# A change to a kernel

A Trainium2 kernel in Tile. Each change is traced through the code before it is run; then its result is given, and at the end why.

## The inputs

From the reference program:

~~~python
D_MODEL = 1024
BATCH = 1
SEQ = 256
DEPTH = 1
GRID_W = 64
CTX_LEN = 256
RET_HEADS = 8
RET_QK_DIM = 64
RET_V_DIM = 128
RET_QK_WIDTH = RET_HEADS * RET_QK_DIM
RET_V_WIDTH = RET_HEADS * RET_V_DIM
CHUNK = 128
ROPE_BASE = 10000.0
FOURIER_GROUPS = 4
FOURIER_GROUP_DIM = 128
FOURIER_WIDTH = FOURIER_GROUPS * FOURIER_GROUP_DIM
Q_OFF = 0
K_OFF = Q_OFF + RET_QK_WIDTH
V_OFF = K_OFF + RET_QK_WIDTH
G_OFF = V_OFF + RET_V_WIDTH
F_OFF = G_OFF + RET_V_WIDTH
IN_COLS = F_OFF + FOURIER_WIDTH
N_BRANCHES = 2
FFN_DIM = 2816
CONV_W = 3
N_MOD = 6
EPS = 1e-6
CHUNK_2 = 64
RMS_EPS = 1e-6
RW_HEADS = 8
RW_HEAD_DIM = 64
RW_WIDTH = RW_HEADS * RW_HEAD_DIM
RW_DECAY_LORA = 64
RW_AAA_LORA = 64
RW_GATE_LORA = 128
RW_GN_EPS = 64e-5
ML_HEADS = 4
ML_HEAD_DIM = 128
ML_WIDTH = ML_HEADS * ML_HEAD_DIM
ML_CONV = 4
ML_NORM_EPS = 1e-5
N_BRANCH = 2
PEER_HEADS = 8
PEER_KEYS = 128
PEER_EXPERTS = PEER_KEYS * PEER_KEYS
PEER_QDIM = 256
PEER_HALF = PEER_QDIM // 2
PEER_TOPK = 16
def setup_inputs(seed=0):
    out = dict(first_inputs(seed))
    for name, value in second_inputs(seed + 1).items():
        if name != "x":
            out[name + "_2"] = value
    return out
def setup_inputs(seed=0):
    import zlib
    import numpy as np
    out = dict(_drawn_inputs(seed))
    spreads = {}
    factors = {'b_mod': 2.731,
     'b_branch_gate': 36.556,
     'conv_b': 6.423,
     'norm1_g_2': 2.767,
     'rw_a0_2': 3.164,
     'rw_k_k_2': 64.0,
     'rw_k_a_2': 4.749,
     'rw_gn_w_2': 41.584,
     'rw_gn_b_2': 41.92,
     'ml_conv_q_b_2': 59.304,
     'ml_conv_k_b_2': 63.312,
     'ml_b_i_2': 64.0,
     'ml_norm_w_2': 39.84,
     'gate_b_2': 7.488,
     'norm2_g_2': 25.536,
     'final_g_2': 7.718}
    for name, (base, spread) in spreads.items():
        noise = np.random.default_rng([zlib.crc32(name.encode()), seed]).standard_normal(out[name].shape)
        drawn = base * np.exp(spread * noise) if base else spread * noise
        out[name] = __import__('jax').numpy.asarray(drawn.astype(out[name].dtype))
    for name, factor in factors.items():
        out[name] = (out[name] * factor).astype(out[name].dtype)
    return out
~~~

## The kernel

This version passes the check below. Parts that the changes do not touch are left out, as marked.

~~~python
import math
from contextlib import ExitStack
import numpy as np
import concourse.bass as bass
import concourse.tile as tile
from concourse import mybir
from concourse._compat import with_exitstack
F32 = mybir.dt.float32
F32R = mybir.dt.float32r
BF16 = mybir.dt.bfloat16
U32 = mybir.dt.uint32
AF = mybir.ActivationFunctionType
ALU = mybir.AluOpType
AX = mybir.AxisListType
PSUM = bass.MemoryType.PSUM
P = 128
T = 256
D = 1024
KT = D // P
NB = T // P
RH = 8
FFN = 2816
NUP = 11
TOPK = 16
PH = 8
START = "ssssmqmfmqmxnlnnn" + "f" + "hssss" + "c" + "qfqfqf"
NUPS = (11, 11, 11, 11)
BESIDE = (("v", 1), ("o", 1), ("q", 1), ("k", 2), ("g0", 2), ("g1", 2), ("g2", 1), ("g3", 1))
EPS = 1e-6
def _blob(parts):
    cols, off, arrs = {}, 0, []
    for name, a in parts:
        a = np.asarray(a, np.float32)
        full = np.zeros((P, int(np.prod(a.shape[1:]))), np.float32)
        full[: a.shape[0]] = a.reshape(a.shape[0], -1)
        cols[name] = (off, a.shape)
        off += full.shape[1]
        arrs.append(full)
    return np.ascontiguousarray(np.concatenate(arrs, axis=1)), cols
def _consts1():
    p = np.arange(P)
    t = np.arange(T)
    inv = (np.float32(10000.0) ** (-np.arange(16, dtype=np.float32) / np.float32(16))).astype(np.float32)
    row = (t // 64).astype(np.float32)
    col = (t % 64).astype(np.float32)
    ang = np.concatenate([row[:, None] * inv, col[:, None] * inv], axis=-1).astype(np.float32)
    cos = np.cos(ang).astype(np.float32).T[p % 32]
    sin = np.sin(ang).astype(np.float32).T[p % 32]
    rot = np.zeros((P, P), np.float32)
    for m in range(P):
        if m % 64 < 32:
            rot[m + 32, m] = -1.0
        else:
            rot[m - 32, m] = 1.0
    al = 2 * np.pi * np.outer(t, t) / T
    dl = np.concatenate([np.cos(al)[:, :129], np.sin(al)[:, 1:128]], axis=1) / 16.0
    ad = 2 * np.pi * np.outer(p, p) / P
    dd = np.concatenate([np.cos(ad), -np.sin(ad), np.sin(ad)], axis=1) / math.sqrt(P)
    global _DFT
    _DFT = np.ascontiguousarray(np.concatenate([dl[:P], dl[P:], dd], axis=1).astype(np.float32))
    c = np.arange(384)[None, :] - 128 - p[:, None]
    return [
        ("rot", rot), ("cos", cos), ("sin", sin),
        ("toepa", np.maximum(c, 0)), ("toepb", np.maximum(-c, 0)),
        ("ip1", np.tile(t + 1, (P, 1))), ("rev", np.tile(T - t, (P, 1))),
    ]
def _consts2():
    p = np.arange(P)
    t = np.arange(T)
    same = (p[:, None] // 64) == (p[None, :] // 64)
# ... lines 71 to 88 left out
    return [
# ... lines 90 to 94 left out
        ("reset", np.tile((t % 64 != 0), (P, 1))),
        ("causal", p[:, None] <= p[None, :]),
    ]
def _cols(v):
    return np.asarray(v).reshape(-1, P).T
# ... lines 100 to 112 left out
def _vec2(i):
    g = lambda n: i[n + "_2"][0]
    parts = [
        ("n1g", _cols(g("norm1_g"))), ("mu", _cols(g("rw_mu"))), ("w0", _cols(g("rw_w0"))),
        ("a0", _cols(g("rw_a0"))), ("kk", _cols(g("rw_k_k"))), ("ka", _cols(g("rw_k_a"))),
        ("rk", _cols(g("rw_r_k").reshape(-1))), ("gnw", _cols(g("rw_gn_w"))), ("gnb", _cols(g("rw_gn_b"))),
        ("cqw", np.stack([_cols(g("ml_conv_q_w")[j]) for j in range(4)], axis=1)), ("cqb", _cols(g("ml_conv_q_b"))),
        ("ckw", np.stack([_cols(g("ml_conv_k_w")[j]) for j in range(4)], axis=1)), ("ckb", _cols(g("ml_conv_k_b"))),
        ("mnw", _cols(g("ml_norm_w"))), ("gb", _cols(g("gate_b"))), ("n2g", _cols(g("norm2_g"))),
        ("bi", g("ml_b_i").reshape(4, 1)), ("bf", g("ml_b_f").reshape(4, 1)),
    ]
    return parts
def _chunks(w, width=512):
    k, n = w.shape
    return np.ascontiguousarray(w.reshape(k // P, P, n // width, width).transpose(2, 1, 0, 3))
def _layout(i):
# ... lines 129 to 132 left out
    io = np.ascontiguousarray(np.stack([np.eye(P), np.ones((P, P)), np.ones((P, P)), np.tile(np.arange(P), (P, 1))], axis=1).astype(np.float32))
# ... lines 134 to 157 left out
    return a, (v1c, k1c), v2c
def pulls(work, n):
    def f():
        for _ in range(n):
            next(work, None)
    return f
class _Slots:
    def __init__(self, pool, classes):
        self.pool = pool
        self.classes = sorted(classes)
        self.free_ = {c: [f"s{c}_{i}" for i in range(n)] for c, n in classes}
        self.at = {}
    def __call__(self, shape, name, dt=F32):
        n = int(np.prod(shape[1:])) * 4
        c = next(c for c, _ in self.classes if c >= n)
        tag = self.free_[c].pop(0)
        t = self.pool.tile(shape, dt, tag=tag, name=name)
        self.at[name] = (c, tag)
        return t
    def free(self, *names):
        for n in names:
            c, tag = self.at.pop(n)
            self.free_[c].append(tag)
class _Builder:
    def __init__(self, tc, a, v1c, v2c, out, dbg):
        self.tc, self.nc, self.a, self.out, self.dbg = tc, tc.nc, a, out, dbg
        self.v1c, self.v2c = v1c, v2c
        self.busy = False
        self.ahead = []
    def dump(self, name, ap):
        if self.dbg is not None and name in self.dbg:
            self.nc.sync.dma_start(self.dbg[name], ap)
    def ps(self, name, dt=F32):
        return self.pp.tile([P, 512], dt, tag="b", name=name, bufs=4)
    def psd(self, name):
        return self.pp.tile([P, 512], F32, tag="d", name=name, bufs=4)
    def tmp(self, shape, name, dt=F32):
        n = int(np.prod(shape[1:]))
        tag, bufs = next(x[1:] for x in ((64, "t0", 8), (256, "t1", 6), (512, "t2", 4)) if x[0] >= n)
        return self.tp.tile(shape, dt, tag=tag, name=name, bufs=bufs)
    def split(self, src, h, l):
        self.nc.scalar.copy(h, src)
        self.nc.vector.tensor_sub(l, src, h.bitcast(F32))
    def weights(self, src, n=512, kts=2):
        nc = self.nc
        w = kts * n
        v = lambda t: t[:, :w].rearrange("p (k n) -> p k n", k=kts)
        wf = v(self.wp.tile([P, 1024], F32, tag="wf", name="wf", bufs=4))
        wh = v(self.wp.tile([P, 1024], F32R, tag="wh", name="wh", bufs=3))
        wl = v(self.wp.tile([P, 1024], F32R, tag="wl", name="wl", bufs=3))
        nc.sync.dma_start(wf, src)
        self.split(wf, wh, wl)
        return wh, wl
    def mm_b(self, ps, w, xs, k0, kts, c0, start, stop, n=P):
        nc, (xh, xl), (wh, wl) = self.nc, xs, w
        for k in range(kts):
            s, e = start and k == 0, stop and k == kts - 1
            p, q = wh[:, k, c0:c0 + n], wl[:, k, c0:c0 + n]
            nc.tensor.matmul(ps, p, xh[:, k0 + k, :], start=s, stop=False, skip_group_check=True)
            nc.tensor.matmul(ps, p, xl[:, k0 + k, :], start=False, stop=False, skip_group_check=True)
            nc.tensor.matmul(ps, q, xh[:, k0 + k, :], start=False, stop=e, skip_group_check=True)
    def mm_a(self, ps, w, xs, k0, kts, b, n, start, stop):
        nc, (xh, xl), (wh, wl) = self.nc, xs, w
        for k in range(kts):
            s, e = start and k == 0, stop and k == kts - 1
            x, y = xh[:, k0 + k, b * P:(b + 1) * P], xl[:, k0 + k, b * P:(b + 1) * P]
            nc.tensor.matmul(ps, x, wh[:, k, :n], start=s, stop=False)
            nc.tensor.matmul(ps, x, wl[:, k, :n], start=False, stop=False)
            nc.tensor.matmul(ps, y, wh[:, k, :n], start=False, stop=e)
    def lin(self, src, kts, n, bs=(), as_=(), beside=None):
        for _ in self.lin_units(src, kts, n, bs, as_, beside):
            pass
    def lin_units(self, src, kts, n, bs=(), as_=(), beside=None):
        pb = [[self.psd("psb").rearrange("p (a t) -> p a t", a=2) for _ in range(n // 256)] for _ in bs]
        pa = [[self.psd("psa") for _ in range(NB)] for _ in as_]
        st = min(1024 // n, kts)
        for k0 in range(0, kts, st):
            w = self.ahead.pop(0) if self.ahead else self.weights(src[:, k0:k0 + st], n, st)
            if beside is not None:
                beside()
            s, e = k0 == 0, k0 + st == kts
            for (x, _), pl in zip(bs, pb):
                for i in range(n // P):
                    self.mm_b(pl[i // 2][:, i % 2], w, x, k0, st, i * P, s and i % 2 == 0, e)
            for (x, _), pl in zip(as_, pa):
                for b in range(NB):
                    self.mm_a(pl[b][:, :n], w, x, k0, st, b, n, s, e)
            yield
        for (_, f), pl in zip(bs, pb):
            for i, ps in enumerate(pl):
                f(ps, 2 * i)
        for (_, f), pl in zip(as_, pa):
            for b, ps in enumerate(pl):
                f(ps[:, :n], b)
    def squares(self, xt, w=None, last=0, warm=False):
        nc = self.nc
        self.pss = self.ps("pss") if self.busy else self.psd("pss")
        for k in range(KT):
# ... lines 256 to 262 left out
            if k >= last:
                nc.tensor.matmul(self.pss[:, :T], self.ones, sq, start=k == last, stop=k == KT - 1)
            yield
    def rstd(self, xt, w=None, eps=None, sums=None):
        nc = self.nc
        if sums is None:
            sums = self.squares(xt, w, warm=w is not None)
        for _ in sums:
            pass
        ps = self.pss
        r = self.tmp([P, T], "rstd")
        nc.scalar.activation(r, ps[:, :T], AF.Sqrt, bias=self.eps if eps is None else eps, scale=1.0 / D)
        nc.vector.reciprocal(r, r)
        return r
    def norming(self, xt, r, mul, add, h, l):
        nc = self.nc
        for k in range(KT):
            t = self.tmp([P, T], "nt")
            nc.vector.scalar_tensor_tensor(t, xt[:, k], mul[:, k:k + 1], r, op0=ALU.mult, op1=ALU.mult)
            if add is None:
                self.split(t, h[:, k], l[:, k])
            else:
                s = add[:, k:k + 1]
                nc.scalar.activation(h[:, k], t, AF.Identity, bias=s)
                nc.vector.scalar_tensor_tensor(l[:, k], t, s, h[:, k].bitcast(F32), op0=ALU.add, op1=ALU.subtract)
            yield
    def normed(self, xt, r, mul, add):
        h, l = (self.hp.tile([P, KT, T], F32R, tag=i, name="hx" + i) for i in "hl")
        return (h, l), self.norming(xt, r, mul, add, h, l)
    def blob(self, src, cols, name, tag, width, queue=None):
        t = self.cp.tile([P, width], F32, tag=tag, name=name)
        (queue or self.nc.sync).dma_start(t[:, :src.shape[1]], src)
        def get(n):
            o, shp = cols[n]
            w = int(np.prod(shp[1:]))
            ap = t[:shp[0], o:o + w]
            if len(shp) == 3:
                ap = ap.rearrange("p (a b) -> p a b", a=shp[1])
            return ap
        return get
    def rope(self, dst, scale):
        nc = self.nc
        def consume(ps, n0):
            s = self.tmp([P, 2, T], "rs")
            nc.scalar.activation(s, ps, AF.Copy, scale=scale)
            pr = self.ps("psr").rearrange("p (a t) -> p a t", a=2)
            for i in range(2):
                nc.tensor.matmul(pr[:, i], self.C1("rot"), s[:, i], start=True, stop=True)
            u = self.tmp([P, 2, T], "ru")
            nc.vector.tensor_mul(u, pr, self.C1("sin")[:, None, :].to_broadcast([P, 2, T]))
            d = dst[:, n0:n0 + 2]
            nc.vector.tensor_mul(d, s, self.C1("cos")[:, None, :].to_broadcast([P, 2, T]))
            nc.vector.tensor_add(d, d, u)
        return consume
    def block1(self, xt):
        nc, tc, a, S = self.nc, self.tc, self.a, self.S
        V = self.V1
        xct = S([P, KT, T], "xct")
        ident, ones = self.ident, self.ones
        cp = self.cp
        cs = cp.tile([P, KT, 2], F32, name="cs")
        nc.scalar.activation(cs, V("cv"), AF.Silu)
        mod = cp.tile([P, 48], F32, name="mod")
        modc = cp.tile([P, 16], F32, name="modc")
        def mod_load(j, k0):
            wf = self.wp.tile([P, 1024], F32, tag="wf", name="wf", bufs=4).rearrange("p (k n) -> p k n", k=2)
            nc.sync.dma_start(wf, a["wmod"][j][:, k0:k0 + 2])
            return wf
        csh = cp.tile([P, KT, 2], F32R, name="csh")
        csl = cp.tile([P, KT, 2], F32R, name="csl")
# ... lines 333 to 377 left out
        m1 = cp.tile([P, 2, KT], F32, name="m1")
        def scales(j):
            js = slice(4 * j, 4 * j + 4)
            for i, m in enumerate((mod, modc)):
                nc.vector.scalar_tensor_tensor(m1[:, i, js], m[:, 8 + 4 * j:12 + 4 * j], 1.0, V("n1w")[:, js], op0=ALU.add, op1=ALU.mult)
# ... lines 383 to 385 left out
        lgp = cp.tile([P, 2, 4], F32, name="lgp")
        lgr = cp.tile([P, 2, 8], F32, name="lgr")
        for i, (p, d) in enumerate((("dfp", "dfr"), ("dbp", "dbr"))):
            nc.scalar.activation(lgp[:, i], V(p), AF.Exp)
            nc.scalar.activation(lgr[:, i], V(d), AF.Exp)
# ... lines 391 to 393 left out
        wctx = cp.tile([P, 2, 2, 8], F32, name="wctx")
# ... lines 395 to 398 left out
        self.fc = fc = cp.tile([P, KT], F32, name="fc")
        nc.vector.tensor_mul(fc, V("fnw"), V("fnw"))
        nc.scalar.activation(fc, fc, AF.Sqrt, bias=self.eps)
        pulls(first, 3)()
        nc.sync.dma_start(xt, a["xt"])
        r = self.rstd(xt)
        first = mod_first(2)
        pulls(first, 4)()
        scales(0)
        hc = tuple(S([P, KT, T], "hc" + i, F32R) for i in "hl")
        hx, soon = self.normed(xt, r, m1[:, 0], mod[:, 0:8])
        qt = S([P, 4, T], "qt")
        f = S([P, 2, 512], "f")
        def fcopy(ps, b):
            nc.scalar.copy(f[:, b], ps)
        gq = self.lin_units(a["win"][0], KT, 512, bs=[(hx, self.rope(qt, 0.125))])
        gf = self.lin_units(a["win"][6], KT, 512, as_=[(hx, fcopy)])
        second = mod_first(1), mod_first(3)
        work = {"s": soon, "m": second[0], "n": second[1], "q": gq, "f": gf}
        for i in START:
            if i == "x":
# ... lines 420 to 428 left out
            else:
                next(work[i], None)
        late = self.norming(xct, rc, m1[:, 1], modc[:, 0:8], *hc)
        kt = S([P, 4, T], "kt")
        kw = S([P, 2, 2, 512], "kw")
        def kctx(ps, b):
            ps = ps.rearrange("p (h d) -> p h d", h=8)
            for i in range(2):
                nc.vector.tensor_mul(kw[:, i, b].rearrange("p (h d) -> p h d", h=8), ps,
                                     wctx[:, i, b, :, None].to_broadcast([P, 8, 64]))
        units = iter(range(1000))
        def beside():
            n = next(units)
            if n < 12 or n % 2 == 0:
                next(rest, None)
        self.lin(a["win"][1], KT, 512, bs=[(hx, self.rope(kt, 1.0))], as_=[(hc, kctx)], beside=pulls(late, 2))
        S.free("xct")
        v = S([P, 2, D], "v")
        vc = S([P, 2, D], "vc")
        for j in range(2):
            def copy_to(dst, j=j):
                def f(ps, b):
                    nc.scalar.copy(dst[:, b, j * 512:(j + 1) * 512], ps)
                return f
            self.lin(a["win"][2 + j], KT, 512, as_=[(hc, copy_to(vc)), (hx, copy_to(v))], beside=beside)
        S.free("hch", "hcl")
        st = S([P, 2, 4, P], "st")
        for i in range(2):
# ... lines 457 to 461 left out
            nc.scalar.copy(st[:, i], ps)
        next(rest)
        S.free("kw", "vc")
        self.dump("qt", qt)
        self.dump("kt", kt)
        self.dump("st", st)
        stat = cp.tile([P, 2, RH, 2], F32, name="stat")
        o = S([P, 2, D], "o")
        for h in range(RH):
            rows = slice(64 * (h % 2), 64 * (h % 2) + 64)
            if h % 2 == 0:
                qd = self.tmp([P, 2, T], "qd")
                for i, n in enumerate(("ip1", "rev")):
                    nc.scalar.activation(qd[:, i], C(n), AF.Exp, scale=lgp[:, i, h // 2:h // 2 + 1])
                    nc.vector.tensor_mul(qd[:, i], qd[:, i], qt[:, h // 2])
# ... lines 477 to 479 left out
            nc.scalar.activation(e, e, AF.Exp)
            nc.vector.tensor_add(e[:, 128:256], e[:, 128:256], ident)
            ps = self.ps("pssc").rearrange("p (a t) -> p a t", a=2)
            pt = self.tmp([P, 2, T], "pt")
# ... lines 484 to 493 left out
            for b in range(2):
                bs = self.tmp([P, 6], "bs")
                nc.vector.bn_stats(bs, po[:, b * P:(b + 1) * P])
                nc.vector.bn_aggr(stat[:, b, h], bs)
            nc.scalar.copy(o[:, :, h * P:(h + 1) * P], po[:, :256].rearrange("p (b e) -> p b e", b=2))
        self.dump("o", o)
        gs = S([P, 2, D], "gs")
        for j in range(2):
            def silu(ps, b, j=j):
                nc.scalar.activation(gs[:, b, j * 512:(j + 1) * 512], ps, AF.Silu)
            self.lin(a["win"][4 + j], KT, 512, as_=[(hx, silu)], beside=beside)
        gr = S([P, KT, T], "gr")
        gf = S([P, KT, T], "gf")
        for j in range(4):
            def gates(ps, n0, j=j):
                for i in range(2):
                    n = 4 * j + n0 + i
                    nc.scalar.activation((gr if n < 8 else gf)[:, n % 8], ps[:, i], AF.Sigmoid, bias=V("bbg")[:, n:n + 1])
            self.lin(a["wbg"][j], KT, 512, bs=[(hx, gates)], beside=beside)
        foh = S([P, 4, T], "foh", F32R)
        fol = S([P, 4, T], "fol", F32R)
# ... lines 515 to 518 left out
        for g in range(4):
# ... lines 520 to 526 left out
            pz = self.ps("psz")
            for i, (w, x) in enumerate(((0, s[:, 0, :129]), (0, s[:, 1, :127]), (1, s[:, 0, 129:]), (2, s[:, 1, 127:254]))):
                o0, o1 = ((0, 129), (129, 256), (1, 128), (129, 256))[i]
                nc.tensor.matmul(pz[:, o0:o1], dd[:, w], x, start=i == 0, stop=i > 1, skip_group_check=True)
            self.split(pz[:, :T], foh[:, g], fol[:, g])
        S.free("f")
        S.free("v", "kt", "qt", "st")
        rs = cp.tile([P, 2, RH], F32, name="rs8")
        nc.scalar.activation(rs, stat[:, :, :, 1], AF.Sqrt, bias=self.eps)
        nc.vector.reciprocal(rs, rs)
        for b in range(2):
            for h in range(RH):
                hs = slice(h * P, (h + 1) * P)
                nc.vector.tensor_scalar(o[:, b, hs], o[:, b, hs], stat[:, b, h, 0:1], rs[:, b, h:h + 1],
                                        op0=ALU.subtract, op1=ALU.mult)
            nc.vector.tensor_mul(o[:, b], o[:, b], gs[:, b])
        roh, rol = (self.hp.tile([P, KT, T], F32R, tag=i, name="ro" + i) for i in "hl")
        for b in range(2):
            for q in range(2):
                pt = self.ps("pstr").rearrange("p (a t) -> p a t", a=4)
                for i in range(4):
                    nc.tensor.transpose(pt[:, i], o[:, b, (4 * q + i) * P:(4 * q + i + 1) * P], ident)
                self.split(pt, roh[:, 4 * q:4 * q + 4, b * P:(b + 1) * P], rol[:, 4 * q:4 * q + 4, b * P:(b + 1) * P])
        S.free("gs", "o")
        mh, ml = self.merge(beside, gr, gf, (a["wro"], KT, (roh, rol)), (a["wfo"], 4, (foh, fol)))
        S.free("foh", "fol", "gr", "gf")
        sums = self.squares(xt, last=3, warm=True)
        def half():
            yield beside()
            yield beside()
            for _ in range(2):
                for _ in range(2):
                    next(sums)
                yield beside()
        half = pulls(half(), 1)
        for j in range(2):
            def yout(ps, n0, j=j):
                for i in range(2):
                    n = 4 * j + n0 + i
                    nc.vector.scalar_tensor_tensor(xt[:, n], ps[:, i], mod[:, 16 + n:17 + n], xt[:, n], op0=ALU.mult, op1=ALU.add)
            self.lin(a["wo"][j], KT, 512, bs=[((mh, ml), yout)], beside=half if j else beside)
        S.free("mh", "ml")
        self.dump("x1", xt)
        for _ in rest:
            pass
        m2 = cp.tile([P, KT], F32, name="m2")
        nc.vector.scalar_tensor_tensor(m2, mod[:, 32:40], 1.0, V("n2w"), op0=ALU.add, op1=ALU.mult)
        r = self.rstd(xt, sums=sums)
        h2, soon = self.normed(xt, r, m2, mod[:, 24:32])
        cw, cb = V("cw"), V("cb")
        acc = [self.ps("acc").rearrange("p (a t) -> p a t", a=2) for _ in range(4)]
        def down(j, fh, fl):
            for k in range(2):
                w = self.weights(a["wdn"][j][:, k:k + 1], D, 1)
                for n in range(8):
                    self.mm_b(acc[n // 2][:, n % 2], w, (fh[:, k:k + 1], fl[:, k:k + 1]), 0, 1, n * P,
                              j == 0 and k == 0 and n % 2 == 0, j == NUP - 1 and k == 1)
            S.free("fh%d" % j, "fl%d" % j)
        late = []
        for j in range(NUP):
            act = {}
            def conv(ps, n0, j=j):
                cv = self.tmp([P, 2, T], "cv")
                for i in range(2):
                    n = (0 if n0 == 0 else 22) + 2 * j + i
                    nc.scalar.activation(cv[:, i], ps[:, i], AF.Identity, bias=cb[:, n:n + 1], scale=cw[:, 1, n:n + 1])
                    nc.vector.scalar_tensor_tensor(cv[:, i, 1:], ps[:, i, :T - 1], cw[:, 0, n:n + 1], cv[:, i, 1:], op0=ALU.mult, op1=ALU.add)
                    nc.vector.scalar_tensor_tensor(cv[:, i, :T - 1], ps[:, i, 1:], cw[:, 2, n:n + 1], cv[:, i, :T - 1], op0=ALU.mult, op1=ALU.add)
                act[n0] = cv
            self.lin(a["wup"][j], KT, 512, bs=[(h2, conv)], beside=None if j else pulls(soon, 2))
            nc.scalar.activation(act[0], act[0], AF.Gelu_apprx_tanh)
            nc.vector.tensor_mul(act[0], act[0], act[2])
# ... lines 599 to 609 left out
        self.dump("x2", xt)
    def merge(self, beside, gr, gf, one, two):
        nc, S = self.nc, self.S
        for j in range(2):
            def first(ps, n0, j=j):
                n = 4 * j + n0
                nc.vector.tensor_mul(gf[:, n:n + 2], ps, gf[:, n:n + 2])
            self.lin(two[0][j], two[1], 512, bs=[(two[2], first)], beside=beside)
        x = one[2]() if callable(one[2]) else one[2]
        mh = S([P, KT, T], "mh", F32R)
        ml = S([P, KT, T], "ml", F32R)
        for j in range(2):
            def second(ps, n0, j=j):
                n = 4 * j + n0
                nc.vector.tensor_mul(gr[:, n:n + 2], ps, gr[:, n:n + 2])
                nc.vector.tensor_add(gr[:, n:n + 2], gr[:, n:n + 2], gf[:, n:n + 2])
                self.split(gr[:, n:n + 2], mh[:, n:n + 2], ml[:, n:n + 2])
            self.lin(one[0][j], one[1], 512, bs=[(x, second)], beside=beside)
        return mh, ml
    def block2(self, xt, C, V):
        nc, tc, a, S = self.nc, self.tc, self.a, self.S
        gp, f = self.cp, self.V1("fnw")
        fn = gp.tile([P, KT], F32, name="fn")
        nc.vector.tensor_mul(fn, f, V("n1g"))
        hx, soon = self.normed(xt, self.rstd(xt, self.fc, self.eps2), fn, None)
        r = self.rstd(xt)
        pre = {}
        def early():
            for n in ("mq", "mk", "og"):
                pre[n] = S([P, 4, T], n)
            for n in ("gr", "gf"):
                pre[n] = S([P, KT, T], n)
        self.early, self.pre, self.yr = early, pre, None
        chain = self.chain(hx, soon, xt, r, C, V)
        next(chain)
        va = self.va = self.cp.tile([P, 2, 4, P + 1], F32, name="va")
        nc.vector.memset(va[:, :, :, P:], 1.0)
        gr, gf = pre["gr"], pre["gf"]
        def vcopy(ps, b):
            nc.scalar.copy(va[:, b, :, :P], ps.rearrange("p (h d) -> p h d", h=4))
        def osig(ps, n0):
            nc.scalar.activation(pre["og"][:, n0:n0 + 2], ps, AF.Sigmoid)
        def gates(j):
            def f(ps, n0):
                for i in range(2):
                    n = 4 * j + n0 + i
                    nc.scalar.activation((gr if n < 8 else gf)[:, n % 8], ps[:, i], AF.Sigmoid, bias=V("gb")[:, n:n + 1])
            return f
        lins = {
            "q": (a["wml"][0], [(hx, self.ml_conv(pre["mq"], "cqw", "cqb", None, V))], []),
            "k": (a["wml"][1], [(hx, self.ml_conv(pre["mk"], "ckw", "ckb", P ** -0.5, V))], []),
            "v": (a["wml"][2], [], [(hx, vcopy)]),
            "o": (a["wml"][3], [(hx, osig)], []),
        }
        for j in range(4):
            lins["g%d" % j] = (a["wg2"][j], [(hx, gates(j))], [])
        def mixing(which):
            for n, m in which:
                w, bs, as_ = lins[n]
                self.lin(w, KT, 512, bs=bs, as_=as_, beside=pulls(chain, m))
        mixing(BESIDE[:6])
        while self.yr is None:
            next(chain)
        def last():
            mixing(BESIDE[6:])
            for _ in chain:
                pass
            return self.ym
        mh, ml = self.merge(pulls(chain, 1), gf, gr, (a["pml"], 4, last), (a["prw"], 4, self.yr))
        S.free("yrh", "yrl", "ymh", "yml", "gr", "gf")
        sums = self.squares(xt, last=3, warm=True)
        half = iter([None] * 2 + [sums] * 2)
        def squares():
            s = next(half)
            if s is not None:
                next(s)
                next(s)
        for j in range(2):
            def yout(ps, n0, j=j):
                n = 4 * j + n0
                nc.vector.tensor_add(xt[:, n:n + 2], ps, xt[:, n:n + 2])
            self.lin(a["wo2"][j], KT, 512, bs=[((mh, ml), yout)], beside=squares if j else None)
        self.sums = sums
        S.free("mh", "ml")
        self.dump("x4", xt)
    def chain(self, hx, soon, xt, r, C, V):
        yield from self.rwkv(hx, soon, xt, r, C, V)
        yield from self.mlstm(C, V)
    def rwkv(self, hx, soon, xt, r, C, V):
        nc, tc, a, S = self.nc, self.tc, self.a, self.S
        ident, rp = self.ident, self.cp
        omu = rp.tile([P, 14], F32, name="omu")
        nc.vector.tensor_scalar(omu, V("mu"), -1.0, 1.0, op0=ALU.mult, op1=ALU.add)
        def shift(dst, m0):
            def consume(ps, n0):
                for i in range(2):
                    d, m = dst[:, n0 + i], m0 + n0 + i
                    nc.scalar.activation(d, ps[:, i], AF.Copy, scale=omu[:, m:m + 1])
                    nc.vector.scalar_tensor_tensor(d[:, 1:], ps[:, i, :T - 1], V("mu")[:, m:m + 1], d[:, 1:], op0=ALU.mult, op1=ALU.add)
            return consume
        zl = self.tmp([P, 2, T], "zl")
        self.lin(a["wlo"][0], KT, 256, bs=[(hx, shift(zl, 12))], beside=pulls(soon, 4))
        self.early()
        zk = S([P, 4, T], "zk")
        self.lin(a["wrw"][1], KT, 512, bs=[(hx, shift(zk, 4))])
        for k in range(KT):
            nc.vector.scalar_tensor_tensor(xt[:, k], xt[:, k], self.V1("fnw")[:, k:k + 1], r, op0=ALU.mult, op1=ALU.mult)
        self.dump("x3", xt)
        zr = S([P, 4, T], "zr")
        zv = S([P, 4, T], "zv")
        z = {}
        first = self.rwkv_first(zl, zk, z, C, V)
        self.lin(a["wrw"][0], KT, 512, bs=[(hx, shift(zr, 0))], beside=pulls(first, 1))
        self.lin(a["wrw"][2], KT, 512, bs=[(hx, shift(zv, 8))], beside=pulls(first, 1))
        for _ in first:
            pass
        lw, at, gt, kk, nr = (z[n] for n in ("lw", "at", "gt", "kk", "nr"))
        self.ml_gates(hx, C, V)
        yield
        kr = S([P, 4, 2, 2, P], "kr")
        bt = S([P, 4, T], "bt")
        bon = S([P, 4, T], "bon")
        oka = rp.tile([P, 4], F32, name="oka")
        nc.vector.tensor_scalar(oka, V("ka"), -1.0, 1.0, op0=ALU.mult, op1=ALU.add)
        pend = rp.tile([P, 4, 4], F32, name="pend")
        sp = lambda x: x.rearrange("p (b t) -> p b t", b=2)
        for n in range(4):
            c = math.exp(-0.5)
            cl = self.tmp([P, T], "cl")
            nc.vector.tensor_tensor_scan(cl, C("reset"), lw[:, n], 0.0, op0=ALU.mult, op1=ALU.add)
# ... lines 740 to 760 left out
            nc.vector.tensor_mul(zk[:, n], zk[:, n], cl)
            yield
        S.free("lw", "at", "kkn", "zr")
        rm = C("rwmask").rearrange("p a t -> p (a t)")
        zs = [self.cp.tile([P, 4, 64], F32, name="zs%d" % i) for i in range(4)]
        nc.vector.memset(zs[0], 0.0)
        yt = S([P, 4, T], "yt")
        for b in range(2):
            bs = slice(b * P, (b + 1) * P)
            tm = {}
            for name, src in (("b", bt), ("k", zk), ("v", zv), ("q", None)):
                d = S([P, 4, P], "tm" + name)
                ps = self.ps("pstm").rearrange("p (a t) -> p a t", a=4)
                for n in range(4):
                    nc.tensor.transpose(ps[:, n], kr[:, n, b, 0] if src is None else src[:, n, bs], ident)
                nc.scalar.copy(d, ps)
                tm[name] = d.rearrange("p n d -> p (n d)")
            yield
            mts = [S([P, 4, 4, P], "mt%d" % i) for i in range(2)]
            mt = lambda h, i: mts[h // 4][:, h % 4, i]
            rt = S([P, RH, P], "rt")
            tt = S([P, RH, P], "tt")
            for h in range(RH):
# ... lines 784 to 790 left out
                if h % 4 == 3:
                    yield
            def turn():
                for g in range(2):
                    ps = self.ps("pstt").rearrange("p (a t) -> p a t", a=4)
                    for y in range(4):
                        nc.tensor.transpose(ps[:, y], rt[:, 4 * g + y], ident)
                    nc.scalar.copy(tt[:, 4 * g:4 * g + 4], ps)
            idb = ident[:, None, :].to_broadcast([P, 4, P])
            for g in range(2):
                ys = slice(4 * g, 4 * g + 4)
                nc.vector.tensor_mul(rt[:, ys], mts[g][:, :, 0], C("lev1t")[:, None, :].to_broadcast([P, 4, P]))
                nc.vector.tensor_sub(rt[:, ys], idb, rt[:, ys])
            turn()
            yield
            for lv in range(1, 6):
                for g in range(2):
# ... lines 808 to 817 left out
                if lv < 5:
                    turn()
                yield
            ktt = S([P, 4, P], "ktt")
            u = S([P, 512], "u")
# ... lines 823 to 835 left out
            nc.scalar.activation(uv, pu, AF.Copy, scale=-1.0)
            yield
            for half in range(2):
                ch = 2 * b + half
# ... lines 840 to 850 left out
                if ch < 3:
# ... lines 852 to 859 left out
                    nc.vector.tensor_mul(z, z, pend[:, :, ch:ch + 1].to_broadcast([P, 4, 64]))
                yield
            ps = self.ps("psy").rearrange("p (n t) -> p n t", n=4)
            for h in range(RH):
# ... lines 864 to 871 left out
            nc.scalar.copy(yt[:, :, bs], ps)
            S.free("tmb", "tmk", "tmv", "tmq", "mt0", "mt1", "rt", "tt", "ktt", "u", "uv")
        S.free("kr", "bt", "zk", "zv")
        yrh = S([P, 4, T], "yrh", F32R)
        yrl = S([P, 4, T], "yrl", F32R)
        for n in range(4):
# ... lines 878 to 892 left out
            self.split(y, yrh[:, n], yrl[:, n])
            yield
        self.dump("yrw", yt)
        S.free("yt", "bon", "grw")
        self.yr = yrh, yrl
    def rwkv_first(self, zl, zk, z, C, V):
        nc, a, S = self.nc, self.a, self.S
        lora = self.wp.tile([P, 1024], F32, tag="wf", name="lora", bufs=4)
# ... lines 901 to 906 left out
        for n in range(4):
# ... lines 908 to 917 left out
            if n % 2:
                yield
        kk = S([P, 4, T], "kkn")
        pn = self.ps("psn")
        for n in range(4):
# ... lines 923 to 925 left out
            nc.tensor.matmul(pn[:8, :T], C("hs")[:, n], sq, start=n == 0, stop=n == 3)
        yield
        nr = self.cp.tile([8, T], F32, name="nr")
        nc.scalar.activation(nr, pn[:8, :T], AF.Sqrt)
        nc.vector.tensor_scalar(nr, nr, 1e-12, None, op0=ALU.max)
        nc.vector.reciprocal(nr, nr)
        z.update(lw=lw, at=at, gt=gt, kk=kk, nr=nr)
        yield
    def ml_gates(self, hx, C, V):
        nc, a = self.nc, self.a
        ident, mp = self.ident, self.cp
        ps = self.ps("psi")
        self.mm_b(ps[:8, :T], self.weights(a["wif"][0], 8, KT), hx, 0, KT, 0, True, True, 8)
        zi = self.tmp([8, T], "zi")
        nc.scalar.copy(zi, ps[:8, :T])
        pf = self.ps("psfg")
        nc.tensor.matmul(pf[:4, :T], C("fsel"), zi, start=True, stop=True)
        fg = self.tmp([4, T], "fgate")
        nc.vector.tensor_scalar(fg, pf[:4, :T], V("bf"), None, op0=ALU.add)
        ea = self.tmp([4, T], "ea")
        nc.scalar.activation(ea, fg, AF.Abs)
        nc.scalar.activation(ea, ea, AF.Exp, scale=-1.0)
        nc.scalar.activation(ea, ea, AF.Ln, bias=1.0)
        nc.vector.scalar_tensor_tensor(fg, fg, 0.0, ea, op0=ALU.min, op1=ALU.subtract)
        bc = self.tmp([4, T], "bc")
        nc.vector.tensor_tensor_scan(bc, self.onesrow[:4], fg, 0.0, op0=ALU.mult, op1=ALU.add)
        gr = self.tmp([4, T], "grr")
        nc.vector.scalar_tensor_tensor(gr, zi[:4], V("bi"), bc, op0=ALU.add, op1=ALU.subtract)
        rho = mp.tile([4, T], F32, name="rho")
        nc.vector.tensor_tensor_scan(rho, self.onesrow[:4], gr, 0.0, op0=ALU.mult, op1=ALU.max)
        mm = self.tmp([4, T], "mm")
        nc.vector.tensor_add(mm, bc, rho)
        gc = mp.tile([P, 2, 2, 4], F32, name="gc")
        ps = self.ps("psgc").rearrange("p (a c) -> p a c", c=4)
        for i, s in enumerate((gr, mm)):
            for b in range(2):
                nc.tensor.transpose(ps[:, 2 * i + b, :], s[:, b * P:(b + 1) * P], ident[:4, :4])
        nc.vector.tensor_copy(gc.rearrange("p a b c -> p (a b) c"), ps[:, :4])
        nc.scalar.activation(gc[:, 1], gc[:, 1], AF.Exp, scale=-1.0)
        self.rho, self.gc = rho, gc
    def ml_conv(self, dst, w, bias, scale, V):
        nc = self.nc
        def consume(ps, n0):
            for i in range(2):
                n = n0 + i
                d = dst[:, n]
                nc.scalar.activation(d, ps[:, i], AF.Identity, bias=V(bias)[:, n:n + 1], scale=V(w)[:, 3, n:n + 1])
                for j in range(3):
                    o = 3 - j
                    nc.vector.scalar_tensor_tensor(d[:, o:], ps[:, i, :T - o], V(w)[:, j, n:n + 1], d[:, o:], op0=ALU.mult, op1=ALU.add)
            d = dst[:, n0:n0 + 2]
            nc.scalar.activation(d, d, AF.Silu)
            if scale is not None:
                nc.vector.tensor_scalar(d, d, scale, None, op0=ALU.mult)
        return consume
    def mlstm(self, C, V):
        nc, tc, a, S = self.nc, self.tc, self.a, self.S
        ident, mp = self.ident, self.cp
        qt, kt, og, va, rho, gc = self.pre["mq"], self.pre["mk"], self.pre["og"], self.va, self.rho, self.gc
        num = S([P, 2, 4, P], "num")
        ymh = S([P, 4, T], "ymh", F32R)
        yml = S([P, 4, T], "yml", F32R)
        den = mp.tile([P, 2, 4], F32, name="den")
        vr = mp.tile([P, 2, 4], F32, name="vr")
        stat = mp.tile([P, 2, 4, 2], F32, name="mstat")
        for h in range(4):
            pr = self.ps("psrho")
            nc.tensor.matmul(pr[:, :T], C("sel4")[:, h], rho, start=True, stop=True)
            pts = []
            for s in range(2):
                t0 = s * P
                n = T - t0
                e = self.tmp([P, T], "me")
                nc.vector.tensor_scalar(e[:, :n], pr[:, t0:T], gc[:, 0, s, h:h + 1], 0.0, op0=ALU.subtract, op1=ALU.max)
                nc.scalar.activation(e[:, :n], e[:, :n], AF.Exp, scale=-1.0)
                nc.vector.tensor_mul(e[:, :P], e[:, :P], C("causal"))
                ps = self.ps("psms")
                nc.tensor.matmul(ps[:, :n], kt[:, h, t0:t0 + P], qt[:, h, t0:], start=True, stop=True)
                pt = self.tmp([P, T], "mpt")
                nc.vector.tensor_mul(pt[:, :n], ps[:, :n], e[:, :n])
                pts.append(pt)
            for b in range(2):
                po = self.ps("psmo")
                for s in range(b + 1):
                    nc.tensor.matmul(po[:, :P + 1], pts[s][:, (b - s) * P:(b - s) * P + P], va[:, s, h, :], start=s == 0, stop=s == b)
                nc.scalar.activation(den[:, b, h:h + 1], po[:, P:P + 1], AF.Abs)
                bs = self.tmp([P, 6], "mbs")
                nc.vector.bn_stats(bs, po[:, :P])
                nc.vector.bn_aggr(stat[:, b, h], bs)
                nc.scalar.copy(num[:, b, h], po[:, :P])
            yield
            if h % 2 == 0:
                continue
            hs = slice(h - 1, h + 1)
            d, r = den[:, :, hs], vr[:, :, hs]
            nc.vector.tensor_max(d, d, gc[:, 1, :, hs])
            nc.vector.reciprocal(d, d)
            nc.vector.tensor_mul(r, stat[:, :, hs, 1], d)
            nc.vector.tensor_mul(r, r, d)
            nc.scalar.activation(r, r, AF.Sqrt, bias=self.eps_ml)
            nc.vector.reciprocal(r, r)
            nc.vector.tensor_mul(r, r, d)
            for g in (h - 1, h):
                for b in range(2):
                    nc.vector.tensor_scalar(num[:, b, g], num[:, b, g], stat[:, b, g, 0:1], vr[:, b, g:g + 1], op0=ALU.subtract, op1=ALU.mult)
                ps = self.ps("pstm2")
                for b in range(2):
                    nc.tensor.transpose(ps[:, b * P:(b + 1) * P], num[:, b, g], ident)
                nc.vector.scalar_tensor_tensor(og[:, g], ps[:, :T], V("mnw")[:, g:g + 1], og[:, g], op0=ALU.mult, op1=ALU.mult)
                self.split(og[:, g], ymh[:, g], yml[:, g])
            yield
        S.free("mq", "mk", "num")
        self.dump("yml", og)
        S.free("og")
        self.ym = ymh, yml
    def residual(self, xt):
        nc = self.nc
        self.acc = [[self.ps("acc") for _ in range(2)] for _ in range(NB)]
        for b in range(NB):
            for k in range(KT):
                nc.tensor.matmul(self.acc[b][k // 4][:, k % 4 * P:(k % 4 + 1) * P], xt[:, k, b * P:(b + 1) * P], self.ident,
                                 start=k % 4 == 0, stop=False, skip_group_check=True)
    def k2(self, shape, name, dt=F32):
        return self.kp.tile(shape, dt, tag="k", name=name, bufs=6)
    def ksm(self, shape, name, dt=F32):
        return self.kp.tile(shape, dt, tag="m", name=name, bufs=8)
    def topk(self, s, b, j):
        nc = self.nc
        neg = -3.0e38
        def best(v, i, x):
            nc.vector.max(v[:, 0:8], x)
            nc.vector.max_index(i[:, 0:8], v[:, 0:8], x)
            nc.vector.match_replace(x, v[:, 0:8], x, neg)
            nc.vector.max(v[:, 8:16], x)
            nc.vector.max_index(i[:, 8:16], v[:, 8:16], x)
        sv = self.ksm([P, 4, TOPK], "sv")
        si = self.ksm([P, 4, TOPK], "si", U32)
        for i in range(4):
            best(sv[:, i], si[:, i], s[:, i])
            if i % 2:
                yield
        sf = self.ksm([P, 4, TOPK], "sf")
        nc.vector.tensor_copy(sf, si)
        cd = self.k2([P, 2, TOPK, TOPK], "cd")
        bv = self.ksm([P, 2, TOPK], "bv")
        bp = self.ksm([P, 2, TOPK], "bp", U32)
        for h in range(2):
            nc.vector.tensor_add(cd[:, h], sv[:, 2 * h, :, None].to_broadcast([P, TOPK, TOPK]),
                                 sv[:, 2 * h + 1, None, :].to_broadcast([P, TOPK, TOPK]))
            best(bv[:, h], bp[:, h], cd[:, h].rearrange("p a b -> p (a b)"))
            yield
        pos = self.ksm([P, 2, 2, TOPK], "pos", U32)
        nc.vector.tensor_scalar(pos[:, 0], bp, 4, None, op0=ALU.logical_shift_right)
        nc.vector.tensor_scalar(pos[:, 1], bp, 15, None, op0=ALU.bitwise_and)
        pf = self.ksm([P, 2, 2, TOPK], "pf")
        nc.vector.tensor_copy(pf, pos)
        for w in range(2):
# ... lines 1083 to 1087 left out
            nc.vector.tensor_reduce(self.pick[b][:, w, 2 * j:2 * j + 2], oh, axis=AX.X, op=ALU.add)
            yield
        mx = self.ksm([P, 2], "mx")
        nc.vector.tensor_copy(mx, bv[:, :, 0])
# ... lines 1092 to 1096 left out
        nc.vector.tensor_mul(self.pick[b][:, 2, 2 * j:2 * j + 2], bv, sm[:, :, None].to_broadcast([P, 2, TOPK]))
        yield
    def experts(self, th, tl):
        nc, a, kp = self.nc, self.a, self.kp
        ident, iota = self.ident, self.iota
        W = self.bp.tile([P, P, T], F32, name="W")
        self.pick = [kp.tile([P, 3, PH, TOPK], F32, tag="pick", name="pick%d" % b, bufs=3) for b in range(NB)]
# ... lines 1104 to 1107 left out
        def settle(keep=0):
            while len(late) > keep:
                late.pop(0)()
        def put(ps):
            n, t0 = self.n, 4 * self.m
            if t0 < T:
                nc.scalar.activation(W[:, n:n + 2, t0:], ps[:, :, t0:], AF.Gelu)
            if t0:
                g = self.k2([P, 2, T], "g")[:, :, :t0]
                nc.scalar.activation(g, ps[:, :, :t0], AF.Gelu)
                nc.vector.tensor_mul(W[:, n:n + 2, :t0], W[:, n:n + 2, :t0], g)
            self.n += 2
# ... lines 1120 to 1132 left out
        def onehot(m):
            p = pt[4 * m // P]
            ts = slice(4 * m % P, 4 * m % P + 4)
            q1 = self.k2([P, 4, P], "q1")
            q2 = self.k2([P, 4, P], "q2")
            for i in range(4):
                t = 4 * m % P + i
                nc.vector.tensor_scalar(q1[:, i], iota, p[:, 0, t:t + 1], p[:, 2, t:t + 1], op0=ALU.is_equal, op1=ALU.mult)
            nc.vector.tensor_tensor(q2, iota[:, None, :].to_broadcast([P, 4, P]), p[:, 1, ts, None].to_broadcast([P, 4, P]), op=ALU.is_equal)
            return q1, q2
        def gates(q1, q2):
            ps = self.psd("psg").rearrange("p (a t) -> p a t", a=4)
            for i in range(4):
                nc.tensor.matmul(ps[:, i], q2[:, i], q1[:, i], start=True, stop=True)
            def put():
                n, t0 = self.n, 4 * self.m
                v = W[:, :, t0:t0 + 4].rearrange("p i t -> p t i")
                if n:
                    nc.vector.tensor_mul(v[:, :, :n], ps[:, :, :n], v[:, :, :n])
                if n < P:
                    nc.scalar.copy(v[:, :, n:], ps[:, :, n:])
                self.m += 1
            return put
        todo = []
        def beside():
            while todo:
                if next(todo[0], 0) is None:
                    return
                todo.pop(0)
        for j in range(4):
            def cq(ps, n0):
                nc.scalar.copy(q[n0 // 2], ps)
            q = [self.k2([P, 2, T], "pq") for _ in range(2)]
            self.lin(a["wq"][j], KT, 512, bs=[((th, tl), cq)], beside=beside)
            while todo:
                beside()
            up()
            sk = self.wp.tile([P, 1024], F32, tag="wf", name="sk", bufs=4)[:, :512].rearrange("p (a t) -> p a t", a=4)
# ... lines 1171 to 1178 left out
            for i in range(1, NUPS[j]):
                up(beside if i % 4 != 3 else None)
        while todo:
            up(beside)
        pt = []
        for b in range(NB):
            ps = self.psd("pspt").rearrange("p (a t) -> p a t", a=4)
            for i in range(3):
                nc.tensor.transpose(ps[:, i], self.pick[b][:, i].rearrange("p h k -> p (h k)"), ident)
            pt.append(kp.tile([P, 3, P], F32, tag="pick", name="pickt%d" % b, bufs=3))
            nc.scalar.copy(pt[b], ps[:, :3])
        G = T // 4
# ... lines 1191 to 1195 left out
            def step(m=m):
                nonlocal q
                r, q = q, onehot(m + 1) if m + 1 < G else None
                settle()
                late.append(gates(*r))
# ... lines 1201 to 1206 left out
        def out(n, b, w, wv):
            (wh, wl), (vh, vl) = w, wv
            x, y = (z[:, n % 2, b * P:(b + 1) * P] for z in (wh, wl))
            for c in range(2):
                cs = slice(c * 512, (c + 1) * 512)
                nc.tensor.matmul(acc[b][c], x, vh[:, 0, cs], start=False, stop=False, skip_group_check=True)
                nc.tensor.matmul(acc[b][c], x, vl[:, 0, cs], start=False, stop=False, skip_group_check=True)
                nc.tensor.matmul(acc[b][c], y, vh[:, 0, cs], start=False, stop=n == P - 1, skip_group_check=True)
# ... lines 1215 to 1224 left out
        fg = self.wp.tile([P, 1024], F32, tag="wf", name="fg", bufs=4)
        nc.sync.dma_start(fg, a["fg"].to_broadcast([P, D]))
        for b in range(NB):
# ... lines 1228 to 1245 left out
            nc.vector.scalar_tensor_tensor(o[1], acc[b][1], r, f[1], op0=ALU.mult, op1=ALU.mult)
            for c, q in enumerate((nc.scalar if b else nc.sync, nc.sync)):
                q.dma_start(self.out[0, b * P:(b + 1) * P, c * 512:(c + 1) * 512], o[c])
@with_exitstack
def tile_blocks(ctx, tc, a, v1c, v2c, out, dbg=None):
    nc = tc.nc
    k = _Builder(tc, a, v1c, v2c, out, dbg)
    gp = k.gp = ctx.enter_context(tc.tile_pool(name="g", bufs=1))
    k.hp = ctx.enter_context(tc.tile_pool(name="h", bufs=1))
    k.wp = ctx.enter_context(tc.tile_pool(name="wp", bufs=1))
    k.pp = ctx.enter_context(tc.tile_pool(name="pp", bufs=1, space=PSUM))
    for n, v in (("eps", EPS), ("eps_gn", 64e-5), ("eps_ml", 1e-5), ("eps2", EPS * EPS)):
        t = gp.tile([P, 1], F32, name=n)
        nc.vector.memset(t, v)
        setattr(k, n, t)
    io = gp.tile([P, 4, P], F32, name="io")
    k.consts = lambda: nc.sync.dma_start(io, a["io"])
    k.ident, k.ones, k.onesrow = io[:, 0], io[:, 1], io[:, 1:3].rearrange("p a t -> p (a t)")
    k.iota = io[:, 3]
    k.warm = gp.tile([P, 1], F32, name="warm")
    with ExitStack() as c0:
        k.cp = c0.enter_context(tc.tile_pool(name="cb", bufs=1))
        k.S = _Slots(c0.enter_context(tc.tile_pool(name="s", bufs=1)), [(2048, 7), (4096, 12), (8192, 6)])
        k.tp = c0.enter_context(tc.tile_pool(name="t", bufs=1))
# ... lines 1270 to 1272 left out
        xt = k.S([P, KT, T], "xt")
        k.block1(xt)
        C = V = k.blob(a["cv2"], v2c, "cv2", "blob", wid, nc.gpsimd)
# ... lines 1276 to 1279 left out
        for i in range(3):
            k.ahead.append(k.weights(a["wq"][0][:, 2 * i:2 * i + 2]))
            pulls(work, 2 if i < 2 else KT)()
    with ExitStack() as c1:
        k.bp = c1.enter_context(tc.tile_pool(name="w", bufs=1))
        k.kp = c1.enter_context(tc.tile_pool(name="k", bufs=1))
        k.experts(th, tl)
def kernel(**inputs):
    import concourse.bacc as _bacc
    from concourse.bass_utils import run_bass_kernel_spmd as _run
    nc = _bacc.Bacc("TRN2", target_bir_lowering=False, num_devices=1)
    arrays, v1c, v2c = _layout(inputs)
    aps = {n: nc.dram_tensor(f"in_{n}_dram", v.shape, mybir.dt.from_np(v.dtype), kind="ExternalInput").ap()
           for n, v in arrays.items()}
    out = nc.dram_tensor("out_0_dram", (1, T, D), F32, kind="ExternalOutput").ap()
    with tile.TileContext(nc) as tc:
        tile_blocks(tc, aps, v1c, v2c, out)
    r = _run(nc, [{f"in_{n}_dram": v for n, v in arrays.items()}], core_ids=[0])
    return r.results[0]["out_0_dram"]
~~~

## The check

Each version is built for the chip and then run in the instruction-level simulator with its race detector on. The run must end, and the outputs must be finite and agree with the reference within bounds. A version can fail by a data race, a semaphore race, a deadlock, NaN or inf, wrong values, a read of memory that it has not written, or a refusal by the build. The simulator fills memory that was never written with NaN and refuses most reads of bytes that still belong to an earlier tile. Tile gives a tile its slot at its first write; tiles of one tag take their slots in the order in which the code first writes them, while other ready work may be reordered; a deadlock over slots is found when the kernel is built.

## Change 1, to the kernel above

~~~diff
--- before.py
+++ after.py
@@ -25,7 +25,7 @@
 PH = 8
 START = "ssssmqmfmqmxnlnnn" + "f" + "hssss" + "c" + "qfqfqf"
 NUPS = (11, 11, 11, 11)
-BESIDE = (("v", 1), ("o", 1), ("q", 1), ("k", 2), ("g0", 2), ("g1", 2), ("g2", 1), ("g3", 1))
+BESIDE = (("v", 4), ("o", 4), ("q", 4), ("k", 4), ("g0", 4), ("g1", 4), ("g2", 1), ("g3", 1))
 EPS = 1e-6
 def _blob(parts):
     cols, off, arrs = {}, 0, []
~~~

### Trace

1. The diff has one hunk. In `BESIDE` the pull counts of "v", "o", "q", "k", "g0", "g1" go from 1, 1, 1, 2, 2, 2 to 4; "g2" and "g3" stay at 1. It feeds `beside=pulls(chain, m)` in `mixing`. It touches the issue order of `chain` (rwkv, then mlstm) against the projections, the PSUM tags "b" and "d", the `_Slots` free lists, and the tiles `va`, `mq`, `mk`, `og`, `gr`, `gf`.

2. Pulls per projection. `lin` has kts = 8, n = 512, `st = min(1024 // n, kts)` = 2, so `beside()` runs 4 times, each before that step's matmuls. The consumers (`vcopy`, `osig`, `ml_conv`, `gates`) are traced after the loop. Old total over `BESIDE[:6]`: 4 × 9 = 36. New: 16 each, so v takes pulls 1–16, o 17–32, q 33–48, k 49–64, g0 65–80, g1 81–96.

3. Yields in `rwkv` after the first `next(chain)`. Scan loop over n: 4. Per block b: 1 after the transposes, 2 at `if h % 4 == 3`, 1 after `turn()`, 5 in the `lv` loop, 1 after `uv`, 2 in the `half` loop, giving 12 per block and 24 for both. The final loop over n gives 4. The printed total is 32. Lines 740–760, 784–790, 808–817, 823–835, 840–871 and 878–892 are left out, so 32 counts printed yields only.

4. Old code. Pull 33 runs past the last rwkv yield, sets `self.yr` and traces mlstm head 0. By then v, o, q, k (pulls 1–20) are fully traced, and pull 33 falls in g1 (29–36). Mlstm yields per head: h=0 one, h=1 two, h=2 one, h=3 two. Reads of `mq` and `mk` follow their writes in program order.

5. New code. Pull 33 is the first pull of the first `beside()` of the q projection, at k0 = 0. It traces `nc.tensor.matmul(ps[:, :n], kt[:, h, t0:t0 + P], qt[:, h, t0:], start=True, stop=True)` with `qt, kt = self.pre["mq"], self.pre["mk"]`. Who has written these? The only writer is `ml_conv`'s `consume`, called at the end of the q lin (after pull 48) and of the k lin (after pull 64). `early()` only declares them. So the first access to both tiles is a read. For mlstm to start after `mk` is written, rwkv would need 64 yields or more, twice the printed count; with that many, mlstm's start would lie beyond k, but nothing printed shows them.

6. The other mlstm operands. `va[:, :, :, :P]` is written by `vcopy` after pull 16, the ones column by the memset; `og` by `osig` after pull 32; `rho` and `gc` by `ml_gates` before the first yield. All precede pull 33, and these reads are sound.

7. End of mlstm. Pulls 33–38 cover the six yields; pull 39 runs `S.free("mq", "mk", "num")`, `S.free("og")` and sets `self.ym`. Later pulls return None through `next(work, None)`. The frees only append tags, and each name is freed once, so `self.at.pop` succeeds. After that `ml_conv` still writes `mq` and `mk`, whose values nobody reads. `ymh` and `yml` are built from unwritten q and k on every schedule.

8. Can the free lists run dry? The chain's own order of `S` and `S.free` is unchanged, and `mixing` allocates nothing from `S`. The next allocations, `mh` and `ml` ([P, 8, 256] fp32, 8192 bytes), follow the end of the chain in both versions and come from a different class than `mq` (4096 bytes). The lists hold the same counts.

9. PSUM slots. Lins hold tag "d" (bufs=4): 2 tiles per projection. The printed chain code uses `self.ps`, tag "b" (bufs=4), each consumed within the chain. More chain steps between matmul groups add no cross dependency between the tags in the printed lines.

10. How the unwritten read shows. A tile gets its slot at its first write, and here `mq` and `mk` are read with no earlier write. The build may reject an access to a tile without a writer; the Trainium skill does not say. If it builds, each `S` tag has one slot, so those bytes were either never written or are an earlier tile's, which the simulator refuses to read.

11. Weighing. The read of `mq` and `mk` before their writes follows from program order and holds on every schedule. It comes before any NaN or wrong value derived from it. A build refusal is the competing form, and extra hidden yields are the only route to a pass. The forecast is a read of memory that the tile has not written.

Verdict before the run: it reads memory that it has not written, or goes out of bounds (chance of passing: 4 in 100).

### Result

The version read memory that it had not written, or went out of bounds.

~~~text
RuntimeError: Attempt to read data for sbuf tensor mk_5483 (id: 712) accessed memory that's uninitialized
~~~

## Why change 1 failed

Another version passed the same check. Against the failing version (the hunks that bear on the fault; 4 others are left out):

~~~diff
--- before.py
+++ after.py
@@ -24,8 +24,9 @@
 TOPK = 16
 PH = 8
 START = "ssssmqmfmqmxnlnnn" + "f" + "hssss" + "c" + "qfqfqf"
+HEADS = (27, 29, 31, 32)
 NUPS = (11, 11, 11, 11)
-BESIDE = (("v", 4), ("o", 4), ("q", 4), ("k", 4), ("g0", 4), ("g1", 4), ("g2", 1), ("g3", 1))
+BESIDE = (("v", 1), ("o", 1), ("q", 1), ("k", 1), ("g0", 2), ("g1", 2), ("g2", 1), ("g3", 1))
 EPS = 1e-6
 def _blob(parts):
     cols, off, arrs = {}, 0, []
@@ -693,8 +691,13 @@
         S.free("mh", "ml")
         self.dump("x4", xt)
     def chain(self, hx, soon, xt, r, C, V):
-        yield from self.rwkv(hx, soon, xt, r, C, V)
-        yield from self.mlstm(C, V)
+        heads = self.mlstm(C, V)
+        for i, _ in enumerate(self.rwkv(hx, soon, xt, r, C, V)):
+            yield
+            if i in HEADS:
+                next(heads)
+        yield from heads
+        yield from self.mlstm_end(V)
     def rwkv(self, hx, soon, xt, r, C, V):
         nc, tc, a, S = self.nc, self.tc, self.a, self.S
         ident, rp = self.ident, self.cp
~~~

The rule comes from the code: a tile's writer must be traced before its reader, and in `mixing` only the pull counts secure that. `lin` calls `beside()` 4 times (8 / 2) and traces `ml_conv`'s `consume` after its loop.

With 4 pulls a call, v takes pulls 1–16, o 17–32, q 33–48 and k 49–64. After the first `next(chain)`, `rwkv` has 4 + 2 × 12 + 4 = 32 printed yields. Pull 33 therefore enters `mlstm` and traces `nc.tensor.matmul(ps[:, :n], kt[:, h, t0:t0 + P], qt[:, h, t0:], start=True, stop=True)` before anything has written `mk` or `mq`. The message names `mk_5483` but no instruction; this matmul, with `kt` as stationary operand, is the only printed reader of `mk` outside `ml_conv`, whose own reads follow its write.

In the original kernel the same line was protected by the counts: k ended at pull 20, and pull 33 fell in g1 (29–36).

The passing version sets v, o, q and k to 1, so `mk` is written after pull 16. `HEADS` starts at 27 and `next(heads)` runs on resumption, so head 0 is traced at pull 28. That cures the order for these counts.

A chip would be harmed too (not run): the code reads q and k ahead of their only writer, so `ymh` and `yml` would come from stale SBUF bytes.

The trace in hindsight. Step 5 decided it: pull 33 opens the q projection, while `mq` and `mk` are written after pulls 48 and 64. No step errs in what decides the fault, but two details of steps 3 and 7 are false. Step 3 lists lines 840–871 as left out, although lines 851 and 860–863 are printed, one `yield` among them. Step 7 says nobody reads the later values of `mq` and `mk`, although `ml_conv` reads them in place; only `mlstm` never sees them. The counts 36, 32, 20, 33–38, 39, 4096 and 8192 all recount.

Step 3 rested on left-out lines. The message shows that `mlstm` started before pull 65, and the last entry of `HEADS`, 32, fits 33 yields indexed from 0.

Step 10 guessed at the form. The result settles that here the build accepts a read traced before the tile's only writer, and the message says "uninitialized", naming neither an earlier tile nor a race. Step 9 rested on printed chain code alone. The trace named no second fault.

To carry over. When a change alters how many steps of a generator are pulled beside each projection, count the yields to find the pull at which each later stage starts. Then check that every tile that stage reads has its writer traced before that pull.
